# A change to a kernel

A Trainium2 kernel in raw Bass. Each change is traced through the code before it is run; then its result is given, and at the end why.

## The inputs

From the reference program:

~~~python
D_MODEL = 1024
BATCH = 1
SEQ = 256
DEPTH = 2
PLE_DIM = 256
GRID_W = 64
NA_HEADS = 8
NA_HEAD_DIM = 64
NA_ROWS = 8
NA_COLS = 16
NA_BAND = 2 * NA_COLS
NA_NCB = GRID_W // NA_COLS
NA_WIDTH = NA_HEADS * NA_HEAD_DIM
MLA_HEADS = 8
MLA_NOPE = 64
MLA_ROPE = 32
MLA_V = 64
MLA_Q_LORA = 768
MLA_KV_LORA = 256
MLA_WIDTH = MLA_HEADS * MLA_V
ROPE_THETA = 10000.0
Q_BLOCK = 128
N_IN = 3 * NA_WIDTH + MLA_Q_LORA + MLA_KV_LORA + MLA_ROPE + 2 * D_MODEL
D_FF = 2816
N_EXPERTS = 8
TOP_K = 2
D_FF_EXPERT = 3584
N_DENSE = (DEPTH + 1) // 2
N_MOE = DEPTH // 2
DEEPNORM_ALPHA = (2 * DEPTH) ** 0.25
DEEPNORM_BETA = (8 * DEPTH) ** -0.25
LN_EPS = 1e-5
RMS_EPS = 1e-6
MASK_VALUE = -1e30
DEPTH_2 = 1
HEAD_DIM = 64
N_HEADS_A = 4
N_HEADS_C = 4
N_HEADS_D = 4
CONV_CH = 4 * HEAD_DIM
CONV_K = 3
MIX_WIDTH = (N_HEADS_A + N_HEADS_C + N_HEADS_D) * HEAD_DIM + CONV_CH
N_GROUPS = MIX_WIDTH // HEAD_DIM
BLOCK = 128
CMP_LEN = 32
CMP_STRIDE = 16
CMP_HIDDEN = 256
SEL_BLOCK = 64
N_SELECT = 16
def setup_inputs(seed=0):
    out = dict(first_inputs(seed))
    for name, value in second_inputs(seed + 1).items():
        if name != "x":
            out[name + "_2"] = value
    return out
def setup_inputs(seed=0):
    import zlib
    import numpy as np
    out = dict(_drawn_inputs(seed))
    spreads = {}
    factors = {'b_gate': 8.0,
     'q_norm_g': 8.0,
     'w_uq': 2.714,
     'kv_norm_g': 8.0,
     'na_rpb': 8.0,
     'moe_b_router': 3.648,
     'b_gate_2': 8.0,
     'g_q_nsa_2': 8.0,
     'g_k_cmp_2': 8.0,
     'g_k_slc_2': 8.0,
     'g_k_win_2': 8.0,
     'pe_k_cmp_2': 7.783,
     'g_q_dil_2': 8.0,
     'g_k_dil_2': 8.0,
     'g_out_2': 3.729,
     'g_ffn_2': 4.663}
    for name, (base, spread) in spreads.items():
        noise = np.random.default_rng([zlib.crc32(name.encode()), seed]).standard_normal(out[name].shape)
        drawn = base * np.exp(spread * noise) if base else spread * noise
        out[name] = jnp.asarray(drawn.astype(out[name].dtype))
    for name, factor in factors.items():
        out[name] = (out[name] * factor).astype(out[name].dtype)
    return out
~~~

## The kernel

This version passes the check below. Parts that the changes do not touch are left out, as marked.

~~~python
from contextlib import ExitStack
import numpy as np
import concourse.bass as bass
from concourse import mybir
from concourse.alu_op_type import AluOpType as ALU
F32 = mybir.dt.float32
F32R = mybir.dt.float32r
I32 = mybir.dt.int32
U32 = mybir.dt.uint32
ACT = mybir.ActivationFunctionType
AX_X = mybir.AxisListType.X
P = 128
# ... lines 13 to 15 left out
DT = D // P
# ... lines 17 to 38 left out
EXPERTS, FFE = 8, 3584
FET = FFE // P
BIAS_ROWS = 6
A_H, C_H, D_H = 4, 4, 4
# ... lines 43 to 48 stand in the diff
for _n, _w in (("qa", 256), ("kca", 64), ("vca", 64), ("ksa", 64), ("vsa", 64), ("kwa", 64), ("vwa", 64),
               ("gta", 12), ("cvb", 256), ("cvc", 256), ("cvu", 256), ("qc", 256), ("kc", 256), ("vc", 256),
               ("qd", 256), ("kd", 256), ("vd", 256)):
    COL2[_n] = (_at, _w)
# ... lines 53 to 65 left out
def ffn_order(f_tiles):
    pairs, downs = f_tiles // 2, -(-f_tiles // 4)
# ... lines 68 to 98 left out
CONST_W = {"ident": 128, "ones": 128, "head_mean": 128, "before": 128, "from_here": 128,
# ... lines 100 to 116 left out
def shape_constants():
# ... lines 118 to 122 left out
    put("ones", 1.0)
# ... lines 124 to 162 left out
class Counts:
    def __init__(self):
        self.a = self.d = self.w = self.m = self.u = self.block = self.unit = self.pair = self.step = 0
def build(nc, t):
    with ExitStack() as ctx:
# ... lines 168 to 173 left out
        def sem(name):
            return ctx.enter_context(nc.semaphore(name))
# ... lines 176 to 200 left out
        def tiles(ap, n):
            return ap.rearrange("p (t s) -> p t s", t=n)
        def const(name):
            return consts[:, slice(*CONST_AT[name])]
# ... lines 205 to 221 left out
        in_x = [parts(name, "weight_ring", [P, DT, SEQ], SLOT * RING + 2048 * i) for i, name in enumerate(("layer_in_short", "layer_in_rest"))]
# ... lines 223 to 238 left out
        shorts = [parts(f"expert_short{i}", of, [P, 2048], first) for i, (of, first) in enumerate(
# ... lines 240 to 271 left out
        GROUP_A, GROUP_CONV, GROUP_STICK, GROUP_D = range(4)
# ... lines 273 to 283 left out
        dve_ps = [ctx.enter_context(nc.psum_tensor(f"dve_ps{i}", [P, 512], F32)) for i in range(2)]
        job_ps = [ctx.enter_context(nc.psum_tensor(f"job_ps{i}", [P, 512], F32)) for i in range(4)]
        score_ps, turn_ps, out_ps = job_ps[0:2], job_ps[2], job_ps[3]
        acc_ps = job_ps
        mix_ps = dve_ps + score_ps
        def acc(j):
            return acc_ps[j // 2][:, (j % 2) * SEQ:(j % 2 + 1) * SEQ]
# ... lines 291 to 297 left out
        down_used = sem("down_used")
# ... lines 299 to 336 left out
        cmp_swapped, keys_swapped = sem("cmp_swapped"), sem("keys_swapped")
        windows_ready, heads_normed, conv_step, conv_done = (
            sem("windows_ready"), sem("heads_normed"), sem("conv_step"), sem("conv_done"))
        mix_root_ready, gate_summed, gate_ready, merge_gates_ready = (
# ... lines 341 to 347 stand in the diff
        def halves(src):
            k, n = src.shape[1], src.shape[2]
            def dmas(slot):
                dst = slot[:, 0:k * n].rearrange("p (k n) -> p k n", k=k)
                h = k // 2
                return [(dst[:, 0:h, :], src[:, 0:h, :]), (dst[:, h:k, :], src[:, h:k, :])]
            return dmas
        def pair_block(w1, w3, p1, p3):
            def dmas(slot):
                return [(tiles(slot[:, i * 2048:(i + 1) * 2048], DT), panel(w, p * 256, (p + 1) * 256))
                        for i, (w, p) in enumerate(((w1, p1), (w3, p3)))]
            return dmas
        def two_panels(w, c0):
            def dmas(slot):
                return [(tiles(slot[:, i * 2048:(i + 1) * 2048], DT), panel(w, c0 + i * 256, c0 + (i + 1) * 256)) for i in range(2)]
            return dmas
        def split_panels(w, c0, c1):
            def dmas(slot):
                middle = c0 + 256
                return [(tiles(slot[:, 0:2048], DT), panel(w, c0, middle)),
                        (tiles(slot[:, 2048:2048 + DT * (c1 - middle)], DT), panel(w, middle, c1))]
            return dmas
        def down_block(w2, g, f_tiles):
            f1 = min(4 * g + 4, f_tiles)
            return halves(w2[4 * g * P:f1 * P, :].rearrange("(f p) n -> p f n", p=P))
        def ple_block(l):
            def dmas(slot):
                return [(tiles(slot[:, 0:2 * D], 2), panel(t["w_ple"][l], 0, D)),
# ... lines 376 to 378 left out
        def ffn_plan(w1, w3, w2, f_tiles):
            return [(pair_block(w1, w3, i, i), "AADD") if kind == "pair" else
                    (down_block(w2, i, f_tiles), "W" * (min(4, f_tiles - 4 * i) // 2)) for kind, i in ffn_order(f_tiles)]
        def lat_blocks(l):
            return [(0, 256), (256, 512), (512, 1024)] if l == 0 else [(0, 512), (512, 1024)]
        def ffn_units(f_tiles, n):
            a, d, w, units = n.a, n.d, n.w, []
            for i, (kind, g) in enumerate(ffn_order(f_tiles)):
# ... lines 387 to 389 left out
                else:
                    for c in range(min(4, f_tiles - 4 * g) // 2):
                        w += 1
                        units.append(("w2", n.block + i, c, 2 * g + c, (down_used, w)))
            return units
        def layer_plan(l):
            w = t["w_in"][l]
            out = [(halves(panel(w, COL_LAT + c0, COL_LAT + c1)), "D" * ((c1 - c0) // P)) for c0, c1 in lat_blocks(l)]
            out += [(two_panels(w, COL_Q), "AAAA"), (two_panels(w, COL_K), "DDDD"), (None, "AA"),
                    (halves(panel(w, COL_ROPE, COL_ROPE + P)), "D"), (two_panels(w, COL_V), "AA"),
                    (halves(panel(t["w_uq"][l], 0, 384)), "AAA"), (halves(panel(t["w_uq"][l], 384, 768)), "AAA"),
                    (halves(panel(t["w_ukv"][l], 0, 1024)), "D" * NOPE_TILES + "DAA"), (None, "D")]
            out += [(two_panels(w, COL_GATE + 512 * i), "AAAA") for i in range(4)]
            out += [(halves(panel(t["w_na_o"][l], 0, D)), "D" * DT), (halves(panel(t["w_mla_o"][l], 0, D)), "D" * DT)]
            out += [(halves(panel(t["w_out"][l], 512 * i, 512 * (i + 1))), "UU") for i in range(2)]
# ... lines 405 to 407 left out
            out += [(halves(panel(t["w_ple_gate"][l], 512 * i, 512 * (i + 1))), "AA") for i in range(2)]
# ... lines 409 to 411 left out
        def loads_of(plan):
            return sum(dmas is not None for dmas, _ in plan)
        plan = layer_plan(0)
        queries_at = [len(lat_blocks(0))]
        ffn_first = [loads_of(plan)]
        ple_block_at = [loads_of(plan) - 3]
        plan += ffn_plan(t["ffn_w1"][0], t["ffn_w3"][0], t["ffn_w2"][0], FT)
        queries_at.append(loads_of(plan) + len(lat_blocks(1)))
        plan += layer_plan(1)
        ple_block_at.append(loads_of(plan) - 3)
        router_at = len(plan) - 3
        plan += [(None, "D")]
        before_moe = loads_of(plan)
        plan += [(None, "A")]
        w = t["w_in_2"]
        in2_at = offsets({i: width for i, width in enumerate(IN2_WIDTHS)})[0]
        first_in2 = loads_of(plan)
        for i, what in enumerate(("DDAAA", "AA", "AA", "AAAA", "AA", "AA")):
# ... lines 430 to 436 stand in the diff
        for at, (dmas, what) in enumerate(plan):
            if dmas:
                tiles_before.append((n.a, n.d))
            n.a, n.d, n.w, n.m, n.u = [at + what.count(kind) for at, kind in zip((n.a, n.d, n.w, n.m, n.u), "ADWMU")]
            if at == router_at:
                x_tok_at = n.a
            if dmas:
                blocks.append((dmas, {"A": (act_tile_ready, n.a), "D": (dve_tile_ready, n.d),
                                      "W": (down_used, n.w), "M": (mix_ready, n.m), "U": (merged_unit_used, n.u)}[what[-1]]))
        total = n
# ... lines 447 to 484 left out
        def add_job(**job):
            jobs.append(dict(dict(keys=SEQ, bias=None, slope=0.0, times=None, vis=None, gate=None, add=False, normed=None, rope=None), **job))
# ... lines 487 to 499 left out
        for swapped in range(2):
            for h in range(A_H):
                window = (h + swapped) % 2
                add_job(kind="far", k=kk[rows(h), swapped, :], v=[(vw if window else vs)[:, i, :] for i in range(QT)],
                        bias=const2["dist"], gate=gate_of[:, :, h, 1 + window], add=swapped == 1,
# ... lines 505 to 509 left out
        for h in range(A_H):
            add_job(kind="far", k=k_cmp[rows(h), :], v=[v_cmp[0:N_CMP, :]], keys=N_CMP, bias=const2["dist_cmp"],
                    vis=const2["vis_cmp"], gate=gate_of[:, :, h, 0], add=True, normed=(heads_normed, 2), **into[h])
# ... lines 513 to 517 left out
        def _(sp):
            def load(i):
                dmas, _ = blocks[i]
                for dst, src in dmas(ring[:, i % RING, :]):
                    sp.dma_start(dst, src).then_inc(weights_here[i % RING], 16)
            def load_expert_block(e, b, base):
                kind, g = MOE_ORDER[b]
                for c in range(2):
                    half = slice(c * 2048, (c + 1) * 2048)
                    sp.dma_start(ring[:, moe_slot(b), half], t[f"moe_{kind}"][e][g][:, half]).then_inc(moe_here[b % SLOTS], 16)
            def load_experts(turn):
                base = EXPERTS * turn
                for b in range(SLOTS):
                    if turn == 0:
                        sp.wait_ge(*(in_units(LAYERS - 1)[-1][2] if b < 2 else blocks[before_moe - SLOTS + b][1]))
                    else:
                        sp.wait_ge(*moe_used(MOE_BLOCKS - SLOTS + b, base - 1))
                    load_expert_block(0, b, base)
                def rest(e):
                    for b in range(SLOTS, MOE_BLOCKS):
                        sp.wait_ge(*moe_used(b - SLOTS, e + base))
                        load_expert_block(e, b, base)
                with sp.Fori(0, EXPERTS - 1) as e:
                    rest(e)
                    for b in range(SLOTS):
                        sp.wait_ge(*moe_used(MOE_BLOCKS - SLOTS + b, e + base))
# ... lines 544 to 548 left out
            sp.dma_start(x[:, 0:h, :], x_rows_of[:, 0:h, :]).then_inc(x_here[0], 16)
            sp.dma_start(first, first_src).then_inc(first_weights, 16)
            sp.dma_start(x[:, h:DT, :], x_rows_of[:, h:DT, :]).then_inc(x_here[1], 16)
            for i in range(2):
                sp.dma_start(second[:, 2 * i:2 * i + 2, :], second_src[:, 2 * i:2 * i + 2, :]).then_inc(weights_here[0], 16)
            for i in range(1, before_moe):
                if i >= RING:
                    sp.wait_ge(*blocks[i - RING][1])
                load(i)
            load_experts(0)
            sp.wait_ge(overflow_ready, 1)
            more = sp.value_load(overflow[0:1, 0:1], min_val=0, max_val=1)
            with sp.If(more > 0):
                for turn in range(1, PASSES):
                    load_experts(turn)
                sp.wait_ge(*moe_used(MOE_BLOCKS - 1, PASSES * EXPERTS - 1))
            for i in range(before_moe, len(blocks)):
                if i < before_moe + RING:
                    sp.wait_ge(*moe_used(MOE_BLOCKS - RING + i - before_moe, EXPERTS - 1))
                else:
# ... lines 569 to 578 stand in the diff
                pool.dma_start(arena_bias[:, :], t["na_rpb"][l]).then_inc(bias_loaded, 16)
            def mask_bias(l):
                pool.wait_ge(bias_loaded, 16 * (l + 1))
                flat = arena_bias[:, :].rearrange("p (n c) -> p n c", c=GRID_W)
                mask = const("na_mask").unsqueeze(1).to_broadcast([P, NA_H * BIAS_ROWS, GRID_W])
                nc.gpsimd.tensor_tensor(flat, flat, mask, ALU.add).then_inc(bias_masked, 1)
# ... lines 585 to 647 left out
            def step(ins):
                nonlocal steps
                steps += 1
                ins.then_inc(conv_step, 1)
                pool.wait_ge(conv_step, steps)
            pool.wait_ge(act_tile_done, conv_inputs - 1)
            step(nc.gpsimd.memset(gu[:, :, 0:2], 0.0))
            step(nc.gpsimd.tensor_tensor(gu[:, :, 2:2 + SEQ], gu[:, :, 2:2 + SEQ], cvc, ALU.mult))
            cw = param("conv_w")
            for k in range(3):
# ... lines 658 to 660 left out
                step(m)
                if k:
                    step(nc.gpsimd.tensor_tensor(conv, conv, tap, ALU.add))
# ... lines 664 to 666 left out
        def _(pe):
# ... lines 668 to 686 left out
            def product(out, lhs, rhs, first=True, last=True, after=None):
                for k in range(len(lhs)):
                    if after:
                        pe.wait_ge(*after(k))
                    m = nc.tensor.matmul(out, lhs[k], rhs[k], start=first and k == 0, stop=last and k == len(lhs) - 1)
# ... lines 692 to 703 left out
            def norm_sum(matrix, src, after=None):
                product(act_bank()[:, 0:SEQ], [matrix] * len(src), src, after=after).then_inc(act_tile_ready, 1)
# ... lines 706 to 716 left out
            def attention(first, pairs, fill):
# ... lines 718 to 736 left out
                def turn(a):
# ... lines 738 to 741 left out
                    for kt in range(len(j["v"])):
                        ks = min(P, j["keys"])
                        for i in range(QT):
                            m = nc.tensor.transpose(turn_ps[0:ks, kt * SEQ + i * P:kt * SEQ + (i + 1) * P],
                                                    probs[:, a % 2, i, kt * P:kt * P + ks], const("ident"))
                    m.then_inc(probsT_ready, 1)
                def values(p):
# ... lines 749 to 753 left out
                    for i in range(tiles_k):
                        for b, j in enumerate(two):
# ... lines 756 to 768 left out
            def split_product(out, w, at, x_parts, after=None):
                short, rest = w
                for k in range(DT):
                    if after:
                        pe.wait_ge(*after(k))
                    for i, (a, x_part) in enumerate(((short, 0), (short, 1), (rest, 0))):
# ... lines 775 to 777 left out
            def residual_rows(l):
                pe.wait_ge(alpha_ready, l + 1)
                for b in range(4):
                    for j in range(4):
                        nc.tensor.matmul(acc_ps[b][:, j * P:(j + 1) * P], x[:, b % 2 * 4 + j, b // 2 * P:(b // 2 + 1) * P],
                                         alpha_ident, start=j == 0, stop=False, skip_group_check=True)
            def merged_rows(l, after):
                for u in range(4):
# ... lines 786 to 788 left out
                    for i in range(QT):
                        for k in range(4):
                            if u < 2 and i == 0:
                                pe.wait_ge(*after(4 * c + k))
                            for p, (a, w) in enumerate(((0, short), (1, short), (0, rest))):
                                m = nc.tensor.matmul(acc_ps[2 * i + u // 2][:, :], merged_parts[a][:, 4 * c + k, i * P:(i + 1) * P], w[:, k, :],
# ... lines 795 to 799 left out
            def ple_rows(l, after, beside=None):
                for i in range(4, 8):
# ... lines 802 to 806 left out
                    for r, bank in enumerate(banks):
                        for k in range(4):
                            if i < 6 and r == 0:
                                pe.wait_ge(*after(4 * c + k))
                            for p, (a, w) in enumerate(((0, short), (1, short), (0, rest))):
# ... lines 812 to 820 left out
            def turn_x(l):
                for i in range(QT):
                    for half in range(2):
                        bank = act_bank()
                        for k in range(4):
                            m = nc.tensor.transpose(bank[:, k * P:(k + 1) * P], x[:, 4 * half + k, i * P:(i + 1) * P], const("ident"))
                        m.then_inc(act_tile_ready, 1)
            def swiglu(f_tiles, after, by_rows=False):
                units = ffn_units(f_tiles, n)
                for u, (kind, block, c, pair, _) in enumerate(units):
# ... lines 831 to 833 left out
                    if kind == "w2":
                        pe.wait_ge(ffn_h_ready, n.pair + pair + 1)
                        short, rest = tiles(short, 2), tiles(rest, 2)
                        for b in range(4 if by_rows else 0):
                            r, half = slice(b // 2 * P, (b // 2 + 1) * P), slice(b % 2 * 512, (b % 2 + 1) * 512)
                            for k in range(2):
                                for i, (w, h) in enumerate(((short, 0), (short, 1), (rest, 0))):
                                    m = nc.tensor.matmul(acc_ps[b][:, :], ff_h[h][:, pair % 4, k, r], w[:, k, half],
                                                         start=(pair == k == i == 0), stop=(2 * pair + k == f_tiles - 1 and i == 2))
                            if 2 * pair + 2 == f_tiles and b < 3:
                                m.then_inc(acc_ready, 1)
                        for j in range(0 if by_rows else DT):
                            at = slice(j * P, (j + 1) * P)
                            for k in range(2):
                                for i, (w, h) in enumerate(((short, 0), (short, 1), (rest, 0))):
# ... lines 849 to 854 stand in the diff
                        short, rest = tiles(short, DT), tiles(rest, DT)
                        for j in range(2):
                            at = slice(j * P, (j + 1) * P)
                            bank = act_bank() if kind == "w1" else dve_bank()
                            m = split_product(bank[:, 0:SEQ], (short, rest), at, ff_x, after if u == j == 0 else None)
                            m.then_inc(act_tile_ready if kind == "w1" else dve_tile_ready, 1)
                n.block += len(ffn_order(f_tiles))
                n.unit += len(units)
                n.pair += f_tiles // 2
            def experts(turn):
                base = EXPERTS * turn
                def tokens(it, rows=x_rows):
                    for k in range(DT):
                        m = nc.tensor.transpose(job_ps[k // 4][:, (k % 4) * CAP:(k % 4 + 1) * CAP],
                                                rows[0:CAP, k * P:(k + 1) * P], const("ident"))
                    m.then_inc(x_rows_turned, 1)
                def up(it, kind, g, c):
# ... lines 872 to 880 left out
                    for k in range(4):
                        for i, (a, w) in enumerate(((x_hi, short), (x_hi, rest), (x_lo, short))):
# ... lines 883 to 885 left out
                def turn_h(it, g):
                    pe.wait_ge(moe_h_full, it * GROUPS_E + (g + 1))
                    for j in range(4):
                        m = nc.tensor.transpose(job_ps[2 + g % 2][:, j * CAP:(j + 1) * CAP], moe_h[0:CAP, j * P:(j + 1) * P],
                                                const("ident"))
                    m.then_inc(moe_h_turned, 1)
                def down(it, g, c):
# ... lines 893 to 900 left out
                    for k in range(2):
                        for i, (h, w) in enumerate(((h_hi, short), (h_hi, rest), (h_lo, short))):
# ... lines 903 to 923 left out
                def last_beside(u):
                    if u == PUT_TURNED:
                        pe.wait_ge(put_picked, turn + 1)
                        for i in range(QT):
                            m = nc.tensor.transpose(job_ps[0][0:CAP, i * P:(i + 1) * P], pick_gate[:, i, :], const("ident"))
# ... lines 929 to 950 left out
                for b in range(4):
                    if b < 2:
                        pe.wait_ge(last_y[b], turn + 1)
                    nc.tensor.matmul(acc_ps[b][:, :], put_gate[0:CAP, b // 2 * P:(b // 2 + 1) * P],
# ... lines 955 to 961 left out
            for l in range(LAYERS):
                xs = k_tiles(x)
                for i, (c0, c1) in enumerate(lat_blocks(l)):
# ... lines 965 to 981 left out
                norm_sum(const("ones"), k_tiles(z, QLT))
# ... lines 983 to 1005 left out
                nc.tensor.matmul(dve_bank()[:, :], const("turn"), q_rope, start=True, stop=True).then_inc(dve_tile_ready, 1)
# ... lines 1007 to 1060 left out
                        nc.tensor.matmul(bank[:, 0:8], const("before"), sel[:, 0, 0:EXPERTS], start=True, stop=True)
# ... lines 1062 to 1072 left out
            norm_sum(const("ones"), k_tiles(work), lambda k: (x_squared, k + 1))
            zs = k_tiles(z)
# ... lines 1075 to 1077 left out
            def two_tiles(bank, lhs, ready, after=None):
                for j in range(2):
                    m = product(bank[:, j * SEQ:(j + 1) * SEQ], [a[:, j * P:(j + 1) * P] for a in lhs], zs, after=None if j else after)
# ... lines 1081 to 1086 left out
            def head_mean_of(squares, count, ready=None):
# ... lines 1088 to 1090 left out
                nc.tensor.matmul(bank[:, 0:count], const("head_mean"), squares, start=True, stop=True)\
# ... lines 1092 to 1106 left out
            def split_rows(u):
                (short, rest), bank = in2_unit(u), act_bank()
                for i in range(QT):
                    for k in range(DT):
                        for p, (w, z_part) in enumerate(((short, 0), (short, 1), (rest, 0))):
# ... lines 1112 to 1115 left out
            product(dve_bank()[:, 0:SEQ], two_columns("ksa"), zs).then_inc(dve_tile_ready, 1)
            head_mean_of(sq_q, 512, (head_squares_ready, 1))
            product(act_bank()[:, 0:SEQ], two_columns("kca"), zs).then_inc(act_tile_ready, 1)
# ... lines 1119 to 1133 left out
            def stick_sums(pair):
                pe.wait_ge(stick_soft, pair + 1)
                for h in (2 * pair, 2 * pair + 1):
                    soft = work[:, 2 * h:2 * h + 2, :]
                    bank = dve_bank()
                    product(bank[:, 0:SEQ], [const("from_here"), const("ones")], k_tiles(soft, QT))
                    nc.tensor.matmul(bank[:, SEQ:2 * SEQ], const("from_here"), soft[:, 1, :], start=True, stop=True)\
# ... lines 1141 to 1159 left out
            def turn_hidden():
                pe.wait_ge(act_tile_done, n.a)
                for at in hid_at:
                    bank = act_bank()
                    for i in range(2):
                        m = nc.tensor.transpose(bank[:, i * N_CMP:(i + 1) * N_CMP], hid_rows[at, i * P:(i + 1) * P],
                                                const("ident")[at, at])
# ... lines 1167 to 1174 left out
            def mix(group, first_j):
                if not mix_w:
                    mix_w.extend([weights(DT, 512), weights(DT, 512)])
                first, last = group == GROUP_CONV, group == GROUP_A
                order = (GROUP_CONV, GROUP_STICK, GROUP_D, GROUP_A)
                for j in range(first_j, first_j + 4):
                    for i in range(2):
                        if j == first_j:
                            pe.wait_ge(group_normed, 2 * order.index(group) + i + 1)
                        k = 2 * group + i
# ... lines 1185 to 1191 stand in the diff
                    split_tiles(0)
                    split_tiles(1)
                elif p == 1:
                    split_rows(2)
# ... lines 1196 to 1226 left out
            mix(GROUP_CONV, 4)
            head_mean_of(sq_grp[GROUP_A], 512, (group_squared, 4))
            mix(GROUP_STICK, 4)
# ... lines 1230 to 1236 stand in the diff
        def _(act):
            n = Counts()
            def ready():
# ... lines 1240 to 1246 left out
            def square(out, src, done, width=None):
                nc.scalar.activation(out, src, ACT.Square).then_inc(done, 1)
            def logs_and_exps():
                nc.scalar.preload_act_table_set("natural_log_exp_and_others")
            def inverse_root_of_sum(two, scale, eps, done):
                read(two[:, 0, :], ACT.Ln, bias=const(eps), scale=scale)
                act.wait_ge(act_tile_done, n.a)
                nc.scalar.activation(two[:, 1, :], two[:, 0, :], ACT.Exp, scale=-0.5).then_inc(done, 1)
            def rows_root(norm):
                for i in range(QT):
                    act.wait_ge(row_spread, QT * norm + i + 1)
                    nc.scalar.activation(row_log[:, i:i + 1], row_mean[:, 2 * i + 1:2 * i + 2], ACT.Ln, bias=const("ln_eps"))\
# ... lines 1259 to 1267 left out
            def inverse_root(out, **kw):
                read(out, ACT.Ln, bias=const("rms_eps")[kw.get("rows", slice(0, P)), :], **kw)
# ... lines 1270 to 1299 left out
            def swiglu(f_tiles, clear=False):
                for f in range(f_tiles):
# ... lines 1302 to 1323 left out
            def experts(turn):
# ... lines 1325 to 1332 left out
                def one(it, e, last):
                    for u in range(UNITS):
# ... lines 1335 to 1339 left out
                        if u == UNITS // 2 and not last:
                            load_rows(e + 1, turn)
                        if u == UNITS - 3 and not last:
# ... lines 1343 to 1346 left out
                        if u == UNITS - 1 and last:
# ... lines 1348 to 1375 left out
            for l in range(LAYERS):
# ... lines 1377 to 1407 left out
                nc.scalar.activation(alpha_ident, const("ident"), ACT.Copy, scale=ALPHA).then_inc(alpha_ready, 1)
# ... lines 1409 to 1472 left out
                for j in range(DT):
                    if l == 0:
                        normed_x(l, 2, j, act_ps + job_ps[0:2])
                    else:
                        act.wait_ge(x_ready, DT * (2 * LAYERS - 1) + j + 1)
                        square(work[:, j, :], x[:, j, :], x_squared)
# ... lines 1479 to 1494 left out
            square(flat(sq_q), dve_ps[d_tiles % 2][:, :], head_squares_ready)
            act.wait_ge(dve_tile_ready, d_tiles + 2)
            square(sq_kk, dve_ps[(d_tiles + 1) % 2][:, 0:SEQ], head_squares_ready)
# ... lines 1498 to 1506 left out
            def stick_logs(pair):
# ... lines 1508 to 1515 left out
                nc.scalar.activation(work[:, part, :], work[:, part, :], ACT.Ln, bias=const("one")).then_inc(stick_log, 1)
# ... lines 1517 to 1520 left out
            def square_group(group):
                square(sq_grp[group], grp[:, 2 * group:2 * group + 2, :], group_squared)
# ... lines 1523 to 1525 left out
            def side(p):
# ... lines 1527 to 1530 left out
                elif p == 1:
                    act.wait_ge(act_tile_done, n.a)
                    square(sq_qkd, qkd, head_squares_ready)
# ... lines 1534 to 1555 left out
                elif p == 5:
# ... lines 1557 to 1564 left out
                    square(sq_cmp, k_cmp, head_squares_ready)
# ... lines 1566 to 1575 left out
                    act.wait_ge(out_copied, LAYERS * layer_pairs + 6)
                    square_group(GROUP_D)
                    root_group(GROUP_D)
            attention(LAYERS * layer_pairs, hybrid_pairs, side)
# ... lines 1580 to 1588 stand in the diff
        @block.vector
        def _(dve):
            n = Counts()
# ... lines 1592 to 1597 left out
            def step(ins):
                n.step += 1
                ins.then_inc(dve_step, 1)
                dve.wait_ge(dve_step, n.step)
# ... lines 1602 to 1605 left out
            def row_spread_of(b, src):
                m = V.bn_stats(row_stats[:, 6 * b:6 * b + 6], src)
                if b % 2:
                    step(m)
# ... lines 1610 to 1615 left out
            def second_norm(l, summed):
                for b in range(4):
                    dve.wait_ge(*summed(b))
                    V.tensor_tensor(row_part(b), row_part(b), acc_ps[b][:, :], ALU.add).then_inc(z_ready, 1)
# ... lines 1620 to 1623 left out
            def first_norm(l):
                def bank(b):
                    return acc_ps[b][:, :]
# ... lines 1627 to 1650 left out
            def attention(first, pairs, between=None, fill=None):
                def maxima(a):
# ... lines 1653 to 1658 left out
                    if j["kind"] == "far":
                        if a == LAYERS * layer_jobs:
                            dve.wait_ge(const2_loaded, 32)
                        step(V.scalar_tensor_tensor(probs[:, b, :, 0:ks], j["bias"], -j["slope"],
                                                    tiles(bank[:, :], QT)[:, :, 0:ks], ALU.mult, ALU.add))
# ... lines 1664 to 1666 left out
                    if j["kind"] == "na":
                        if a % layer_jobs == 0:
                            dve.wait_ge(bias_masked, a // layer_jobs + 1)
                        for i in range(QT):
                            first = 2 * (QT - 1 - i)
                            m = V.tensor_tensor_reduce(probs[:, b, i, :], bank[:, i * SEQ:(i + 1) * SEQ],
                                                       j["bias"][:, first:first + SEQ // GRID_W, :], 1.0, MASKED,
                                                       ALU.add, ALU.max, rinv[:, b, i:i + 1])
                        step(m)
                    else:
                        step(V.tensor_reduce(rinv[:, b, :], src, AX_X, ALU.max))
                    V.tensor_scalar(neg_max[:, b, :], rinv[:, b, :], -1.0, None, ALU.mult).then_inc(max_ready, 1)
                def normalise(a):
# ... lines 1680 to 1682 left out
                    if j["times"] is not None:
                        for i in range(QT):
                            m = V.tensor_tensor_reduce(probs[:, b, i, :], probs[:, b, i, :], j["times"][:, i, :], 1.0, 0.0,
                                                       ALU.mult, ALU.add, sums[:, b, i:i + 1])
                        step(m)
                    step(V.reciprocal(rinv[:, b, :], sums[:, b, :]))
                    if j["gate"] is not None:
                        step(V.tensor_tensor(rinv[:, b, :], rinv[:, b, :], j["gate"], ALU.mult))
# ... lines 1691 to 1697 left out
                def output(p):
# ... lines 1699 to 1701 left out
                    if j["add"]:
                        dve.wait_ge(out_copied, p)
                        V.tensor_tensor(j["out"], j["out"], src, ALU.add).then_inc(out_copied, 1)
# ... lines 1705 to 1762 left out
            def swiglu(units):
                w_first = [sem_value for kind, _, _, pair, (_, sem_value) in units if kind == "w2" and pair == 0][0]
                for u, (kind, _, _, pair, _) in enumerate(units):
                    if kind == "w1":
                        n_act = 2
                    elif kind == "w3":
# ... lines 1769 to 1774 left out
                        if pair >= 4:
                            dve.wait_ge(down_used, w_first + pair - 4)
# ... lines 1777 to 1787 left out
            def router():
                bank = ready()
                V.tensor_tensor(logits, tiles(bank[:, 0:16], QT),
                                param("router_b").unsqueeze(1).to_broadcast([P, QT, 8]), ALU.add).then_inc(dve_tile_done, 1)
# ... lines 1792 to 1805 left out
                V.tensor_tensor(sel[:, :, :], onehot[:, 0], onehot[:, 1], ALU.add).then_inc(sel_ready, 1)
# ... lines 1807 to 1831 left out
            def experts(turn):
# ... lines 1833 to 1842 left out
                def last_rows(it, u):
# ... lines 1844 to 1851 left out
                    if u in ROWS_SUMMED:
# ... lines 1853 to 1855 left out
                        V.scalar_tensor_tensor(own, x_rows, g[:, i:i + 1], own, ALU.mult, ALU.add).then_inc(y_weighed, 1)
# ... lines 1857 to 1885 left out
            for l in range(LAYERS):
# ... lines 1887 to 1929 left out
                V.tensor_tensor(q_rope, q_rope, tmp[:, :, :], ALU.add).then_inc(dve_tile_done, 1)
# ... lines 1931 to 1933 left out
                V.tensor_tensor(k_rope, tmp[:, 1, :], tmp[:, 0, :], ALU.add).then_inc(dve_tile_done, 1)
# ... lines 1935 to 1949 left out
                for j in range(DT):
                    step(V.tensor_tensor(tmp[:, j % 2, :], ready()[:, 0:SEQ], gates[1][:, j, :], ALU.mult))
                    V.tensor_tensor(merged[:, j, :], merged[:, j, :], tmp[:, j % 2, :], ALU.add).then_inc(dve_tile_done, 1)
# ... lines 1953 to 2011 left out
                else:
# ... lines 2013 to 2015 left out
                    with dve.If(more > 0):
                        for turn in range(1, PASSES):
                            dve.wait_ge(y_summed, QT * turn)
                            for b in range(4):
                                dve.wait_ge(last_scattered, 4 * (turn - 1) + b + 1)
                                V.tensor_tensor(z[:, 2 * b:2 * b + 2, :], z[:, 2 * b:2 * b + 2, :], tiles(acc_ps[b][:, :], 2),
                                                ALU.add).then_inc(turn_added, 1)
                            dve.wait_ge(turn_added, 4 * turn)
                            V.tensor_scalar(last_place, last_place, -float(CAP), None, ALU.add).then_inc(place_moved, 1)
# ... lines 2025 to 2028 left out
                if l == 0:
                    second_norm(l, lambda b: (acc_ready, b + 2) if b < 3 else (down_used, n.w))
# ... lines 2031 to 2033 left out
            for j in range(DT):
# ... lines 2035 to 2037 left out
                V.tensor_scalar(x[:, j, :], (dve_ps + job_ps[0:2])[j // 2][:, j % 2 * SEQ:(j % 2 + 1) * SEQ], param("ln2_g")[:, at],
                                param("ln2_b")[:, at], ALU.mult, ALU.add).then_inc(x_ready, 1)
            V.tensor_scalar(g_q8[:, 0:1], param("g_q_nsa"), HD ** -0.5, None, ALU.mult)
            step(V.tensor_scalar(g_q8[:, 1:2], param("g_q_dil"), HD ** -0.5, None, ALU.mult))
# ... lines 2042 to 2072 left out
            V.tensor_tensor(gate_l, gta, param("b_gate_2").unsqueeze(1).to_broadcast([P, QT, 12]), ALU.add)\
                .then_inc(gate_summed, 1)
            def windows():
                dve.wait_ge(cmp_swapped, 32)
                for of_v, win, pe_name in ((0, win_k, "pe_k"), (1, win_v, "pe_v")):
                    for half, r in enumerate((lower, upper)):
                        src = cmp_in[:, (half + of_v) % 2, :]
                        for part in range(2):
                            a = src[r, part * 16:part * 16 + 16 * N_CMP].rearrange("p (n s) -> p s n", s=16)[:, half::2, :]
                            e = param(pe_name)[r, part * 8:part * 8 + 8].unsqueeze(2).to_broadcast([HD, 8, N_CMP])
                            m = V.tensor_tensor(win[r, part * 8:part * 8 + 8, :], a, e, ALU.add)
                    m.then_inc(windows_ready, 1)
            def stick_soft_of(pair):
                dve.wait_ge(stick_log, pair + 1)
                part = slice(4 * pair, 4 * pair + 4)
                V.scalar_tensor_tensor(work[:, part, :], z[:, part, :], 0.0, work[:, part, :], ALU.max, ALU.add)\
# ... lines 2089 to 2099 left out
            def between(p):
                if p == 0:
                    dve.wait_ge(gate_ready, 1)
                    step(V.tensor_scalar(gate_s, gate_s, 1.0, None, ALU.add))
                    step(V.reciprocal(gate_s, gate_s))
                elif p == 4:
                    for h in range(C_H):
                        V.tensor_tensor(z[:, 2 * h:2 * h + 2, :], tiles(ready()[:, :], 2), const2["past"], ALU.add)\
# ... lines 2108 to 2141 left out
            a_tiles[0] = total.a - FFT2 - 1
            at = counts(ffn_first[1])
            at.a += 1
            units = ffn_units(FFT2, at)
            split_w(units, 0)
# ... lines 2147 to 2157 stand in the diff
                if j < DT:
                    V.scalar_tensor_tensor(z[:, j, :], x[:, j, :], param("g_ffn")[:, j:j + 1], std[:, 1, :],
                                           ALU.mult, ALU.mult).then_inc(rms_ready, 1)
                if 1 <= j <= DT:
                    dve.wait_ge(rms_ready, DT + j)
                    V.tensor_copy(ff_x[0][:, j - 1, :], z[:, j - 1, :]).then_inc(ffn_x_short, 1)
                if j >= 2:
                    dve.wait_ge(ffn_x_short, DT * LAYERS + j - 1)
# ... lines 2166 to 2174 stand in the diff
    f = {k: np.asarray(v) for k, v in inputs.items()}
    def column(v):
        return v.reshape(-1, P).T
    def twice(v):
# ... lines 2179 to 2216 left out
    for name in ("w_in_2", "w1_k_cmp_2", "w1_v_cmp_2", "w_out_2", "w_gate_2", "w_up_2", "w_down_2"):
# ... lines 2218 to 2230 left out
~~~

## The check

Each version is built for the chip and then run in the instruction-level simulator with its race detector on. The run must end, and the outputs must be finite and agree with the reference within bounds. A version can fail by a data race, a semaphore race, a deadlock, NaN or inf, wrong values, a read of memory that it has not written, or a refusal by the build. The simulator fills memory that was never written with NaN and refuses most reads of bytes that still belong to an earlier tile. The race detector takes semaphore waits and drains, with what follows from them, as order. Queue order serves between TensorE's matmuls and transposes, except in the row-tile case below; on another engine it does not order a compute instruction's write after an earlier compute instruction's read, whatever the distance. It also counts as data races, when nothing orders them, two engines on one PSUM bank and 32-partition quadrant, reads included; two matmuls from different row tiles of one tiling mode into one bank and quadrant; and two Pool instructions in which different Q7 cores both read or both write the same 16 partitions, the cores being counted from each operand's start partition. A wait on an engine's compute instruction covers its earlier compute instructions. Most reads of SBUF or PSUM bytes last written under another tensor's name are refused, padding included.

## Change 1, to the kernel above

~~~diff
--- before.py
+++ after.py
@@ -43,6 +43,7 @@
 CMP_LEN, CMP_STRIDE = 32, 16
 N_CMP = (SEQ - CMP_LEN) // CMP_STRIDE + 1
 CMP_HID = 256
+LAST_STEPS = ((0, 2), (2, 4), (4, 6), (6, 7), (7, 8))
 FFT2 = 2816 // P
 COL2 = {}
 _at = 0
@@ -341,7 +342,8 @@
             sem("mix_root_ready"), sem("gate_summed"), sem("gate_ready"), sem("merge_gates_ready"))
         stick_log, stick_soft, stick_attn = sem("stick_log"), sem("stick_soft"), sem("stick_attn")
         group_normed, mix_ready, x_mixed = sem("group_normed"), sem("mix_ready"), sem("x_mixed")
-        x_mixed_squared = sem("x_mixed_squared")
+        x_mixed_squared, x_folded = sem("x_mixed_squared"), sem("x_folded")
+        last_sums = sem("last_sums")
         out_ready, out_stored = sem("out_ready"), sem("out_stored")
         def panel(w, c0, c1):
             return w[:, c0:c1].rearrange("(k p) n -> p k n", p=P)
@@ -430,7 +432,7 @@
             plan += [(halves(panel(w, *in2_at[i])) if i == 0 else split_panels(w, *in2_at[i]), what)]
         plan += [(None, "DDDD"), (halves(panel(t["w1_k_cmp"], 0, CMP_HID)), "A"), (halves(panel(t["w1_v_cmp"], 0, CMP_HID)), "A"),
                  (None, "DDAADDAAADAAA")]
-        plan += [(halves(panel(t["w_out_2"], 512 * i, 512 * (i + 1))), "MM") for i in range(2)]
+        plan += [(halves(panel(t["w_out_2"], 512 * i, 512 * (i + 1))), "MMM" if i else "MM") for i in range(2)]
         ffn_first.append(loads_of(plan))
         plan += [(None, "A")] + ffn_plan(t["w_gate_2"], t["w_up_2"], t["w_down_2"], FFT2)
         blocks, n, tiles_before = [], Counts(), []
@@ -569,10 +571,10 @@
                     sp.wait_ge(*blocks[i - RING][1])
                 load(i)
             out_rows = t["out"].rearrange("(k p) s -> p k s", p=P)
-            for b in range(4):
-                sp.wait_ge(out_ready, b + 1)
-                sp.dma_start(out_rows[:, 2 * b:2 * b + 2, :], x[:, 2 * b:2 * b + 2, :]).then_inc(out_stored, 16)
-            sp.wait_ge(out_stored, 16 * 4)
+            for i, (j0, j1) in enumerate(LAST_STEPS):
+                sp.wait_ge(out_ready, i + 1)
+                sp.dma_start(out_rows[:, j0:j1, :], x[:, j0:j1, :]).then_inc(out_stored, 16)
+            sp.wait_ge(out_stored, 16 * len(LAST_STEPS))
         @block.gpsimd
         def _(pool):
             def load_bias(l):
@@ -849,6 +851,8 @@
                                     m = nc.tensor.matmul(acc(j), w[:, k, at], ff_h[h][:, pair % 4, k, :],
                                                          start=(pair == k == i == 0 and j % 2 == 0),
                                                          stop=(2 * pair + k == f_tiles - 1 and i == 2), skip_group_check=True)
+                            if 2 * pair + 2 == f_tiles and (j % 2 or j == DT - 2) and j < DT - 1:
+                                m.then_inc(last_sums, 1)
                         m.then_inc(down_used, 1)
                         n.w += 1
                     else:
@@ -1185,7 +1189,7 @@
                         m = nc.tensor.matmul(mix_ps[j // 2][:, j % 2 * SEQ:(j % 2 + 1) * SEQ], mix_w[j // 4][:, k, j % 4 * P:(j % 4 + 1) * P],
                                              work[:, k, :], start=first and i == 0 and j % 2 == 0, stop=last and i == 1,
                                              skip_group_check=True)
-                    if last and j % 2:
+                    if last and (j % 2 or j == DT - 2):
                         m.then_inc(mix_ready, 1)
             def side(p):
                 if p == 0:
@@ -1230,7 +1234,8 @@
             mix(GROUP_D, 4)
             for first_j in (0, 4):
                 mix(GROUP_A, first_j)
-            norm_sum(const("ones"), zs, lambda k: (x_mixed_squared, k // 2 + 1))
+            mixed_squares = [(x_folded, 1), (x_mixed_squared, 3), (x_mixed_squared, 3), (x_mixed_squared, 4), (x_mixed_squared, 5)]
+            norm_sum(const("ones"), [zs[0]] + zs[4:], lambda k: mixed_squares[k])
             swiglu(FFT2, lambda k: (ffn_x_split, DT * LAYERS + k + 1))
             assert (n.a, n.d, n.w, n.block) == (total.a, total.d, total.w, len(blocks)), (n.a, n.d, total.a, total.d)
         @block.scalar
@@ -1580,9 +1585,9 @@
             act.wait_ge(out_copied, LAYERS * layer_pairs + hybrid_pairs)
             square_group(GROUP_A)
             root_group(GROUP_A)
-            for b in range(4):
-                act.wait_ge(x_mixed, b + 1)
-                square(z[:, 2 * b:2 * b + 2, :], x[:, 2 * b:2 * b + 2, :], x_mixed_squared)
+            for i, (j0, j1) in enumerate(LAST_STEPS):
+                act.wait_ge(x_mixed, i + 1)
+                square(z[:, j0:j1, :], x[:, j0:j1, :], x_mixed_squared)
             mix_root()
             swiglu(FFT2)
             assert n.a == total.a
@@ -2147,11 +2152,15 @@
             norm_group(3, GROUP_A)
             dve.wait_ge(group_normed, DT)
             split_w(units, 1)
-            for b in range(4):
-                dve.wait_ge(mix_ready, b + 1)
-                V.tensor_tensor(x[:, 2 * b:2 * b + 2, :], x[:, 2 * b:2 * b + 2, :], tiles(mix_ps[b][:, :], 2), ALU.add)\
+            for i, (j0, j1) in enumerate(LAST_STEPS):
+                dve.wait_ge(mix_ready, i + 1)
+                V.tensor_tensor(x[:, j0:j1, :], x[:, j0:j1, :], tiles(mix_ps[j0 // 2][:, :], 2)[:, j0 % 2:j0 % 2 + j1 - j0, :], ALU.add)\
                     .then_inc(x_mixed, 1)
-            dve.wait_ge(x_mixed, 4)
+                if i == 1:
+                    dve.wait_ge(x_mixed_squared, 2)
+                    step(V.tensor_tensor(z[:, 0:2, :], z[:, 0:2, :], z[:, 2:4, :], ALU.add))
+                    V.tensor_tensor(z[:, 0, :], z[:, 0, :], z[:, 1, :], ALU.add).then_inc(x_folded, 1)
+            dve.wait_ge(x_mixed, len(LAST_STEPS))
             act_tiles(1)
             dve.wait_ge(mix_root_ready, 2)
             for j in range(DT + 2):
@@ -2166,9 +2175,9 @@
                     V.tensor_tensor(ff_x[1][:, j - 2, :], z[:, j - 2, :], ff_x[0][:, j - 2, :], ALU.subtract)\
                         .then_inc(ffn_x_split, 1)
             swiglu(units)
-            dve.wait_ge(down_used, total.w)
-            for b in range(4):
-                V.tensor_tensor(x[:, 2 * b:2 * b + 2, :], x[:, 2 * b:2 * b + 2, :], tiles(acc_ps[b][:, :], 2), ALU.add)\
+            for i, (j0, j1) in enumerate(LAST_STEPS):
+                dve.wait_ge(*((last_sums, i + 1) if j1 < DT else (down_used, total.w)))
+                V.tensor_tensor(x[:, j0:j1, :], x[:, j0:j1, :], tiles(acc_ps[j0 // 2][:, :], 2)[:, j0 % 2:j0 % 2 + j1 - j0, :], ALU.add)\
                     .then_inc(out_ready, 1)
             assert n.d == total.d and a_tiles[0] == total.a, (n.d, total.d, a_tiles, total.a)
 def lay_out(inputs):
~~~

### Trace

1. Hunks in order.
- `LAST_STEPS = ((0, 2), (2, 4), (4, 6), (6, 7), (7, 8))`: five steps over tiles j of x, the last pair split.
- New semaphores `x_folded`, `last_sums`.
- Plan: the second `w_out_2` block counts "MMM", so its release waits for `mix_ready` 5.
- SP: five stores of `x[:, j0:j1, :]` on `out_ready` 1..5; final wait `out_stored` 80.
- PE `swiglu`: `last_sums` incremented on the last pair for some j; banks `acc_ps`.
- PE `mix`: `mix_ready` also incremented at `j == DT - 2`; banks `mix_ps`.
- PE `norm_sum`: five operands `[zs[0]] + zs[4:]`, waits from `mixed_squares`.
- ACT: five squares of x into z on `x_mixed` 1..5.
- DVE: five adds from `mix_ps[j0 // 2]`; fold of z tiles 0..3 into tile 0; wait `x_mixed` 5.
- DVE end: five adds from `acc_ps[j0 // 2]` on `last_sums` or `down_used`.

2. Counts of `mix_ready`. With D = 1024 and P = 128, DT = 8. For `GROUP_A`, `last` is true; `mix(GROUP_A, 0)` covers j = 0..3 and `mix(GROUP_A, 4)` covers j = 4..7. The condition `j % 2 or j == DT - 2` holds at j = 1, 3, 5, 6, 7, giving values 1, 2, 3, 4, 5. The plan has "MM" then "MMM": n.m = 2, then 5. Block 0 of `w_out_2` is `mix_w[0]`, last read at j = 3 (value 2); block 1 is last read at j = 7 (value 5). Both releases match the last reader, and 5 is reached.

3. The `mix_ps` banks. `mix_ps = dve_ps + score_ps` is four tensors of [128, 512] fp32, 2048 bytes a partition, one bank each. The matmul writes `mix_ps[j // 2][:, j % 2 * SEQ:(j % 2 + 1) * SEQ]`, so j = 6 goes to columns 0..255 and j = 7 to columns 256..511 of `mix_ps[3]`, which is `job_ps[1]`, all 128 partitions. The DVE loop by hand:
- i = 0, (0, 2): waits `mix_ready` 1 (j = 1 done), reads `mix_ps[0]` whole; PE's remaining writes go to banks 1..3.
- i = 1, (2, 4): waits 2 (j = 3), reads `mix_ps[1]`.
- i = 2, (4, 6): waits 3 (j = 5), reads `mix_ps[2]`.
- i = 3, (6, 7): waits 4 (j = 6), reads `tiles(mix_ps[3][:, :], 2)[:, 0:1, :]`, columns 0..255.
- i = 4, (7, 8): waits 5 (j = 7), reads columns 256..511.

Is the read at i = 3 ordered against the two matmuls of j = 7 into the same bank? Those matmuls follow j = 6 on PE. The only wait in the loop is `if j == first_j: pe.wait_ge(group_normed, ...)`, taken at j = 4, not j = 7. So PE does not wait on the DVE read before writing columns 256..511. The DVE read waits for `mix_ready` 4, raised by j = 6's last matmul, which covers earlier PE instructions only. Its other earlier wait in the loop, `x_mixed_squared` 2, comes from ACT squares that follow `x_mixed` 1 and 2, which follow `mix_ready` 1 and 2; nothing there reaches j = 7. The Trainium skill, "PSUM — Partial Sum Buffer", states that a TensorE write and a VectorE read on one bank and 32-partition quadrant collide even at disjoint columns, and that the guard must be by bank and quadrant, not by address. The check counts this pair as a data race. The finding: DVE read of `job_ps[1]` columns 0..255 and PE writes to its columns 256..511 are unordered on every schedule.

4. The fold and the norm. At i = 1 DVE issues the add with `x_mixed` 2, then waits `x_mixed_squared` 2: ACT's squares of z tiles 0..1 and 2..3, which need `x_mixed` 1 and 2, both already issued, so no cycle forms. `step(z[0:2] += z[2:4])` waits on itself through `dve_step`, then `z[0] += z[1]` raises `x_folded` 1. All operands are SBUF from partition 0. PE's list: k = 0 reads `zs[0]` after `x_folded` 1; k = 1, 2 read tiles 4, 5 after `x_mixed_squared` 3 (ACT step (4, 6)); k = 3 reads tile 6 after 4; k = 4 reads tile 7 after 5. The sum over partitions with `ones` of tiles 0+1+2+3, 4, 5, 6, 7 equals the former sum of eight. ACT's later squares write tiles 4..7, disjoint from the fold. The later `scalar_tensor_tensor(z[:, j, :], ...)` follows `mix_root_ready` 2; `mix_root` is left out, and the fold's last write is covered if that chain passes through the norm sum, which waits `x_folded`. No fault in the printed lines here.

5. Counts of `last_sums`. The increment sits in `for j in range(0 if by_rows else DT)`, so a `by_rows` call adds none. The printed final call `swiglu(FFT2, ...)` has `by_rows` false; FFT2 = 22, the last pair is 10, 2·10 + 2 = 22. The condition `(j % 2 or j == DT - 2) and j < DT - 1` holds at j = 1, 3, 5, 6: values 1..4. j = 7 carries `down_used` alone, so no matmul gets two increments. The call for layer 0 is left out; DVE's `second_norm(l, ... (acc_ready, b + 2) ...)` waits on `acc_ready`, which the printed code raises in the `by_rows` branch, consistent with no earlier `last_sums` increments. DVE waits 1, 2, 3, 4 for j1 = 2, 4, 6, 7, then `down_used` total.w for j1 = 8; each value is reached.

6. The `acc_ps` banks. `acc(j)` is `acc_ps[j // 2][:, (j % 2) * SEQ:...]`, so j = 6 and 7 share `job_ps[3]`. Steps 0..2 read banks 0..2 after j = 1, 3, 5 complete, with PE then on higher banks. Step 3 reads columns 0..255 of `job_ps[3]` after `last_sums` 4 (j = 6), while the six matmuls of j = 7 (two k, three products) write columns 256..511 with no wait between. This is a second collision of the same kind as in step 3, met later in the run. The removed `dve.wait_ge(down_used, total.w)` was the wait that had covered every bank.

7. Stores. `out_ready` rises five times on DVE; SP stores tiles 0..1, 2..3, 4..5, 6, 7 to disjoint rows of `out`, each after its add. `out_stored` is awaited only at 80, the full count of five DMAs, so sharing the semaphore is sound.

8. Weighing. Counts, shapes and values agree; nothing points to a deadlock or a build refusal, two more semaphores being the only growth. Two unordered PE-write against DVE-read pairs exist on one bank and all four quadrants. The first met is in `mix`: the read of `mix_ps[3]` at `mix_ready` 4 against the j = 7 matmuls. The second is in the last `swiglu` on `acc_ps[3]`. The forecast is a data race, a PSUM bank conflict on `job_ps[1]`.

Verdict before the run: it fails with a data race (chance of passing: 4 in 100).

### Result

The version failed with a data race.

~~~text
PsumBankConflict: PSUM bank conflict (core 0): DVE READ(job_ps1) and the earlier PE WRITE(job_ps1) both use PSUM bank 5, partitions 0-31, and nothing orders them: the earlier instruction is PE instruction #8960 and engine DVE is only synchronized with PE instructions through #8958.
Prior Instruction I-9031 :  PE Matmult out=[dt.float32@job_ps1_set+256:[[512, 128], [1, 256]]] in=[dt.float32@work_set+256:[[2048, 128], [1, 256]], dt.float32@weight_ring_set+9088:[[28672, 128], [1, 128]]] start_tensor_calc=False stop_tensor_calc=True tile_size=(128, 128) tile_position=(0, 0)  update:S[mix_ready]++1
Current Instruction I-14998 : DVE TensorTensor wait:S[mix_ready]>=4 out=[dt.float32@residual_set+1536:[[2048, 128], [1, 256]]] in=[dt.float32@residual_set+1536:[[2048, 128], [1, 256]], dt.float32@job_ps1_set:[[512, 128], [1, 256]]] op=AluOpType.add  update:S[x_mixed]++1
~~~

## Trying a fix

Step 3 found it: PE #8960 is j = 7's closing matmul into `job_ps1` +256, while the DVE add, on `mix_ready` 4, is synchronized only through #8958. Both adds of the shared bank must wait for 5. Step 6's twin on `acc_ps[3]` needs `down_used` at `total.w`.

~~~diff
--- before.py
+++ after.py
@@ -2154,5 +2154,5 @@
             split_w(units, 1)
             for i, (j0, j1) in enumerate(LAST_STEPS):
-                dve.wait_ge(mix_ready, i + 1)
+                dve.wait_ge(mix_ready, i + 1 if j1 < DT - 1 else len(LAST_STEPS))
                 V.tensor_tensor(x[:, j0:j1, :], x[:, j0:j1, :], tiles(mix_ps[j0 // 2][:, :], 2)[:, j0 % 2:j0 % 2 + j1 - j0, :], ALU.add)\
                     .then_inc(x_mixed, 1)
@@ -2177,5 +2177,5 @@
             swiglu(units)
             for i, (j0, j1) in enumerate(LAST_STEPS):
-                dve.wait_ge(*((last_sums, i + 1) if j1 < DT else (down_used, total.w)))
+                dve.wait_ge(*((last_sums, i + 1) if j1 < DT - 1 else (down_used, total.w)))
                 V.tensor_tensor(x[:, j0:j1, :], x[:, j0:j1, :], tiles(acc_ps[j0 // 2][:, :], 2)[:, j0 % 2:j0 % 2 + j1 - j0, :], ALU.add)\
                     .then_inc(out_ready, 1)
~~~

Steps (6, 7) and (7, 8) now both follow the last matmul into their shared bank; earlier steps read banks that PE has left. The five adds, squares and stores and the fold remain. All awaited counts are reached: `mix_ready` 5 and `last_sums` 3, with PE waiting for neither add, so no cycle forms. The risk left is a fault in the fold or behind left-out lines, such as an unexpected earlier `last_sums` increment; it looks small. Chance of passing: 88 in 100.

The patched version passed the check.

The run confirms both waits together; neither was tested alone, and the patched version was not run on a chip. It cures the fault, giving up only the start of tile 6's add, and of the square or store behind it, before j = 7's matmuls have ended. The forecast's "PE waiting for neither add" is false: `norm_sum` waits for both through `x_mixed_squared` 4 and 5, but after `mix_ready` 5, so no cycle forms. The increments at `j == DT - 2` remain. No printed line waits for the values `mix_ready` 4 or `last_sums` 4, but the waits for `mix_ready` 5, by the DVE and in the release of the second `w_out_2` block, still count the first of these increments.

## Why change 1 failed

The rule, in the message and in the Trainium skill, "PSUM — Partial Sum Buffer": two engines on one bank and quadrant collide even at disjoint columns. Before the change, `if last and j % 2` raised value 4 only at j = 7, so the wait for it covered the bank's last write. By that page a chip is harmed when the accesses overlap: a collision error and mostly wrong reads (not run).

The trace in hindsight. The forecast before the first run was right, and step 3 decided it. Its remark that the wait under `j == first_j` is taken at j = 4 holds for `mix(GROUP_A, 4)`, the call that covers j = 7; the earlier call takes it at j = 0. Step 8's "on one bank" holds for each pair by itself; the pairs lie in two banks, those of `job_ps[1]` and `job_ps[3]`. Step 4 rested on the left-out `mix_root`, step 5 on the left-out layer 0 call of `swiglu`; the patched version keeps the fold and the `last_sums` waits 1..3 and passes, which settles both doubts for the simulator. The collision of step 6 was never reported by a run; the patched version orders that pair too.

To carry over. When a consumer's step is split finer than a PSUM bank, map each step to its bank and check that every access by another engine to the same bank and quadrant, to other columns too, is ordered before or after it. For a VectorE read among matmuls, either its wait covers the last matmul into that bank and quadrant, or the matmuls that come later wait for the read.
